# A change to a kernel

A Trainium2 kernel in raw Bass. Each change is traced through the code before it is run; then its result is given, and at the end why.

## The inputs

From the reference program:

~~~python
D_MODEL = 1024
BATCH = 1
SEQ = 1024
DEPTH = 1
DEC_BATCH = 8
DEC_SEQ = 1
PAST_LEN = 8192
PAGE_SIZE = 128
LRU_W = D_MODEL
LRU_HEADS = 16
LRU_BLOCK = LRU_W // LRU_HEADS
LRU_C = 8.0
CONV_W = 4
SSD_INNER = D_MODEL
SSD_HEADS = 16
SSD_HEAD_DIM = SSD_INNER // SSD_HEADS
SSD_GROUPS = 2
SSD_STATE = 128
SSD_CHUNK = 128
SSD_CONV_DIM = SSD_INNER + 2 * SSD_GROUPS * SSD_STATE
MIX_W = LRU_W + SSD_INNER
IN_COLS = 2 * LRU_W + SSD_INNER + SSD_CONV_DIM + SSD_HEADS
SPLITS = (LRU_W, 2 * LRU_W, 2 * LRU_W + SSD_INNER, 2 * LRU_W + SSD_INNER + SSD_CONV_DIM)
N_EXPERT_GROUPS = 4
EXPERTS_PER_GROUP = 8
N_EXPERTS = N_EXPERT_GROUPS * EXPERTS_PER_GROUP
TOP_K = 2
D_FF_EXPERT = D_MODEL // 2
MOE_BLOCK = 128
N_MOD = 6
LN_EPS = 1e-5
RMS_EPS = 1e-6
kernel_name = 'hymba_rglru_ssd_hmoe_step'
~~~

The reference program's inputs, by name, type and shape:

~~~text
x_prompt: float32 [1, 1024, 1024]
x_sample: float32 [8, 1, 1024]
c_prompt: float32 [1, 1024]
c_sample: float32 [8, 1024]
state_lru_conv: float32 [1, 8, 3, 1024]
state_lru_h: float32 [1, 8, 1024]
state_ssd_conv: float32 [1, 8, 3, 1536]
state_ssd: float32 [1, 8, 16, 64, 128]
w_ada: float32 [1, 1024, 6144]
b_ada: float32 [1, 6144]
w_in: float32 [1, 1024, 4624]
lru_conv_w: float32 [1, 4, 1024]
lru_conv_b: float32 [1, 1024]
lru_wa: float32 [1, 16, 64, 64]
lru_ba: float32 [1, 16, 64]
lru_wx: float32 [1, 16, 64, 64]
lru_bx: float32 [1, 16, 64]
lru_lambda: float32 [1, 1024]
lru_norm_g: float32 [1, 1024]
ssd_conv_w: float32 [1, 4, 1536]
ssd_conv_b: float32 [1, 1536]
ssd_dt_bias: float32 [1, 16]
ssd_a_log: float32 [1, 16]
ssd_d: float32 [1, 16]
ssd_norm_g: float32 [1, 1024]
w_out: float32 [1, 2048, 1024]
ln1_g: float32 [1, 1024]
ln1_b: float32 [1, 1024]
w_rg: float32 [1, 1024, 4]
b_rg: float32 [1, 4]
w_re: float32 [1, 1024, 32]
b_re: float32 [1, 32]
w_gate: float32 [1, 32, 1024, 512]
w_up: float32 [1, 32, 1024, 512]
w_down: float32 [1, 32, 512, 1024]
ln2_g: float32 [1, 1024]
ln2_b: float32 [1, 1024]
~~~

## The kernel

This version passes the check below. Parts that the changes do not touch are left out, as marked.

~~~python
from contextlib import ExitStack
import numpy as np
import concourse.bass as bass
from concourse import mybir
F32 = mybir.dt.float32
F32R = mybir.dt.float32r
I32 = mybir.dt.int32
U32 = mybir.dt.uint32
ALU = mybir.AluOpType
ACT = mybir.ActivationFunctionType
AX = mybir.AxisListType
P = 128
D = 1024
KT = D // P
SEQ = 1024
NT = SEQ // P
DEC = 8
CONV = 4
HEADS = 16
HD = 64
STATE = 128
XBC = D + 4 * STATE
XT = XBC // P
COL_G, COL_Z, COL_XBC = D, 2 * D, 3 * D
COL_DT = COL_XBC + XBC
NE = 32
NG = 4
EG = NE // NG
FF = 512
CAP = 128
NOV = 16
NMOD = 6
TE = SEQ + DEC * CONV
CH = TE // 3
S0 = SEQ + CONV - 1
ALPHA = 2.0 ** 0.25
LN_EPS = 1e-5
RMS_EPS = 1e-6
LRU_C = 8.0
class Chain:
    def __init__(self, eng, sem, base=0):
        self.eng, self.sem, self.base, self.n = eng, sem, base, 0
    def __call__(self, ins):
        self.n += 1
        ins.then_inc(self.sem, 1)
        self.eng.wait_ge(self.sem, self.base + self.n)
def build_step(nc, x_prompt, x_sample, c_prompt, c_sample, state_lru_conv, state_lru_h, state_ssd_conv,
# ... lines 48 to 53 left out
    def sb(name, shape, dt=F32, scope=None):
        return (scope or ctx).enter_context(nc.sbuf_tensor(name, shape, dt))
    def dram(name, shape, dt=F32):
        return nc.dram_tensor(name, shape, dt, kind="Internal").ap()
    with ctx:
        NTT = NT + 1
        NBLK = NE + NOV
        NO_TOKEN = 4096
# ... lines 62 to 85 left out
        PS = ctx.enter_context(nc.psum_tensor("PS", [P, 8, 512], F32))
        WORDS, SPLIT = 47640, 23936
        BIG = 2 * KT * TE + 4 * D
# ... lines 89 to 104 left out
        Dch = sb("Dch", [P, KT], scope=first)
        def at(off, *dims, parts=P, base=None):
            n = int(np.prod(dims))
            a = base
            if base is None:
                a, off = (arena, off) if off < SPLIT else (upper, off - SPLIT)
            assert off + n <= a.shape[1], (off, dims)
            v = a[0:parts, off:off + n]
            if len(dims) == 2:
                v = v.rearrange("p (a b) -> p a b", a=dims[0])
# ... lines 115 to 125 left out
        DT, DTA, ACS, TOT, CD, DXW = [dtr[:, i, :, :] for i in range(6)]
# ... lines 127 to 133 left out
        BC = at(8448, 4, TE)
# ... lines 135 to 153 left out
        SEG, ER = [at(A0 + 2048 * i, HEADS, P) for i in range(2)]
        zst, ysC, xw, xdt = [at(18816 + 1024 * i, KT, P) for i in range(4)]
        S = [at(12672 + 1024 * i, KT, P) for i in range(2)]
# ... lines 157 to 167 left out
        NS = 6
# ... lines 169 to 174 left out
        EX = at(45184, KT, P, parts=HEADS)
# ... lines 176 to 179 left out
        def sem(name):
            s = nc.alloc_semaphore(name)
            in_first.append(s)
            return s
        out_stored = ctx.enter_context(nc.semaphore("out_stored"))
        wo_loaded = [ctx.enter_context(nc.semaphore(f"wo_loaded{i}")) for i in range(4)]
# ... lines 186 to 292 left out
        with nc.Block() as block:
            @block.sync
            def _(sp):
                sp.dma_start(cin[0:1, :], c_prompt).then_inc(c_loaded, 16)
                sp.dma_start(cin[1:9, :], c_sample).then_inc(c_loaded, 16)
                def load_w(col, b):
                    sp.dma_start(wsl[b], win_t[:, :, bass.ds(col, P)]).then_inc(w_loaded[b], 16)
                def load_late(n):
                    k, chunk = n % KT, 4 * (1 + n // KT)
                    sp.dma_start(late[n % 2], wada_t[:, k, chunk * 512:(chunk + 4) * 512])\
                        .then_inc(late_loaded[n % 2], 16)
                for t in range(0, NT, 2):
                    sp.dma_start(xt[t], x_prompt[0, t * P:(t + 1) * P, :]).then_inc(xt_loaded[t], 16)
                def load_pair(c):
                    for s in range(2):
                        sp.dma_start(pair[c][s], wada_t[:, :, s * D + 256 * c:s * D + 256 * (c + 1)])\
                            .then_inc(pair_loaded[c], 16)
# ... lines 310 to 343 left out
                for j in range(NT):
# ... lines 345 to 349 left out
                    if j > 0:
                        sp.wait_ge(y_mm, j)
                    else:
                        sp.wait_ge(yr_ready, KT)
                        for i in range(NS):
# ... lines 355 to 389 left out
            def _(gp):
# ... lines 391 to 443 left out
                with gp.Fori(0, 4) as i:
                    for b in range(2):
                        gp.wait_ge(xo_ready[b], i + 1)
                        gp.dma_start(x_d[bass.ds(i * 2 + b, 1), :, :].rearrange("a p t -> (a p) t"),
                                     xo[b]).then_inc(xo_stored[b], 16)
                        gp.wait_ge(xo_stored[b], i * 16 + 16)
# ... lines 450 to 452 left out
                def z_out(n):
                    b, i = n % 2, n // 2
                    gp.wait_ge(xo_ready[b], i + 7)
                    gp.dma_start(z_d[n], xo[b]).then_inc(xo_stored[b], 16)
                def s0_in(k):
                    if k >= NS:
                        gp.wait_ge(sn_stored[k % NS], 16 * (k // NS))
                    gp.dma_start(s0[k % NS], s_in[k]).then_inc(s0_loaded[k % NS], 16)
                def sn_out(k):
                    gp.wait_ge(yr_ready, k + 1)
                    gp.dma_start(s_out[k], s0[k % NS]).then_inc(sn_stored[k % NS], 16)
# ... lines 464 to 524 left out
            def copy3(b):
                return PS[:, b:b + 3, 0:CH]
            @block.scalar
            def _(act):
# ... lines 529 to 533 left out
                def xnT_out(t):
                    act.wait_ge(xnT_mm, t + 1)
                    act.activation(uT[:, :, t * P:(t + 1) * P],
                                   PS[:, 2 * (t % 2):2 * (t % 2) + 2, :].rearrange("p a (k t) -> p (a k) t", t=P),
                                   ACT.Copy).then_inc(xnT_ready, 1)
                act.wait_ge(c_zeroed, 2)
                for t in range(NT + 1):
                    rows = P if t < NT else DEC
                    act.wait_ge(var_ready, t + 1)
                    act.activation(lnst[0:rows, t % 2, 14:15], lnst[0:rows, t % 2, 13:14], ACT.Sqrt,
# ... lines 544 to 549 left out
                def conv_tile(b, r, t):
# ... lines 551 to 560 left out
                    act.wait_ge(hist_set[b], r + 1)
                    act.activation(cso[:, bass.ds(t + KT, 1), 0:3].rearrange("p a k -> p (a k)"),
                                   xb2[b][:, SEQ:SEQ + 3], ACT.Copy).then_inc(al, 1)
                    act.activation(cso[:, bass.ds(t + KT, 1), 3:27].rearrange("p a (r k) -> p (a r) k", k=3),
                                   rows[:, :, 1:4], ACT.Copy).then_inc(al, 1)
                    act.wait_ge(al, t * 2 + 2)
# ... lines 567 to 569 left out
                def w_high(b, r, raw=None):
                    act.wait_ge(w_loaded[b], r * 16 + 16)
                    act.wait_ge(proj_mm[b], r)
                    act.activation(wss[b][:, 0, :, :], wsl[b] if raw is None else raw, ACT.Copy).then_inc(wh_ready[b], 1)
                w_high(0, 0)
                for k in range(KT):
# ... lines 576 to 582 left out
                def z_tile(b, i):
                    act.wait_ge(proj_mm[b], i + 7)
                    act.wait_ge(xo_ready[b], i + 6)
                    act.activation(cth[b].rearrange("p (a t) -> p a t", a=3), copy3(3 * b), ACT.Tanh,
                                   scale=0.5).then_inc(cth_ready[b], 1)
# ... lines 588 to 604 left out
                def s_decay(k):
                    act.wait_ge(vector_once, EX_READY)
                    act.wait_ge(s0_loaded[k % NS], 16 * (k // NS) + 16)
                    for n in range(DEC):
                        ins = act.activation(s0[k % NS][:, n, :], s0[k % NS][:, n, :], ACT.Copy,
                                             scale=exd[:, k, DEC + n:DEC + n + 1])
                    ins.then_inc(s_decayed, 1)
# ... lines 612 to 696 left out
            def _(pe):
# ... lines 698 to 703 left out
                def ada(bank, k, w):
                    for g in range(4):
                        mm = pe.matmul(PS[32 * g:32 * g + 32, bank, :], cT[:, k, :], w[:, 512 * g:512 * g + 512],
                                       start=(k == 0), stop=(k == KT - 1))
                    return mm
                def x_turn(t):
                    pe.wait_ge(xn_ready, t + 1)
                    pe.wait_ge(xnT_ready, t - 1) if t > 1 else None
                    for k in range(KT):
                        mm = pe.transpose(PS[:, 2 * (t % 2) + k // 4, P * (k % 4):P * (k % 4) + P],
                                          xt[t][:, k * P:(k + 1) * P], ident[:, :])
                    mm.then_inc(xnT_mm, 1)
# ... lines 716 to 748 left out
                PARTS = ((0, 0), (0, 1), (1, 0))
                def project_split(b, w_round, by_slice=False, half_way=None):
                    pe.wait_ge(wh_ready[b], w_round + 1)
                    pe.wait_ge(wl_ready[b], w_round + 1)
                    for k in range(KT):
                        if half_way is not None and k == KT // 2:
                            half_way()
                        if by_slice and k in (2, 4):
# ... lines 757 to 812 left out
                def expand_heads():
                    pe.wait_ge(vector_once, DCH_READY)
                    for k in range(KT):
                        mm = pe.matmul(PS[:, 6, 16 * k:16 + 16 * k], EX[:, k, :], dcT, start=True, stop=True)
                    mm.then_inc(tensor_once, 1)
# ... lines 818 to 834 left out
                def chunk_products(j):
                    part = slice(j * P, (j + 1) * P)
                    if j > 0:
                        pe.wait_ge(ysc_ready, j)
                    for g in range(2):
                        pe.matmul(PS[:, 6, P * g:P * g + P], BC[:, g, part], BC[:, 2 + g, part], start=True, stop=True)
                    for g in range(2):
                        mm = pe.transpose(PS[:, 7, P * g:P * g + P], BC[:, g, part], ident[:, :])
                    mm.then_inc(cb_mm, 1)
                pe.wait_ge(xo_ready[0], 10)
                pe.wait_ge(vector_once, EX_READY)
                for j in range(NT):
# ... lines 847 to 855 left out
                    if j > 0:
                        pe.wait_ge(thi_ready, j)
                    else:
                        pe.wait_ge(xo_ready[1], 10)
                    project_split(1, j + 10)
# ... lines 861 to 902 left out
            def _(ve):
                step = Chain(ve, vc)
                def log1p_exp_minus(out, x, z, s, s2, q):
                    step(ve.tensor_scalar(s, z, 2.0, None, ALU.add))
                    step(ve.reciprocal(s, s))
                    step(ve.tensor_tensor(s, s, z, ALU.mult))
                    step(ve.tensor_tensor(s2, s, s, ALU.mult))
                    step(ve.tensor_scalar(q, s2, 1.0 / 15, None, ALU.mult))
                    for c in (13, 11, 9, 7, 5, 3):
                        step(ve.scalar_tensor_tensor(out=q, in0=q, scalar=1.0 / c, in1=s2, op0=ALU.add, op1=ALU.mult))
                    step(ve.scalar_tensor_tensor(out=q, in0=q, scalar=1.0, in1=s, op0=ALU.add, op1=ALU.mult))
                    step(ve.tensor_scalar(out, x, 0.0, None, ALU.max))
                    step(ve.scalar_tensor_tensor(out=out, in0=q, scalar=2.0, in1=out, op0=ALU.mult, op1=ALU.add))
# ... lines 916 to 922 left out
                def lam_rates():
                    ve.wait_ge(scalar_once, LAMEXP)
                    log1p_exp_minus(lamv[0], lamv[2], lamv[1], lamv[3], lamv[4], lamv[5])
                    step(ve.tensor_scalar(spl[:, :, 0], lamv[0], LRU_C / 2, None, ALU.mult))
                    step(ve.tensor_scalar(spl[:, :, 1], lamv[0], -LRU_C / 2, None, ALU.mult))
                def x_stats(t, rows):
                    q, d = slice(0, rows), t % 2
                    ve.wait_ge(xt_loaded[t], 16)
                    for h in range(2):
                        ve.bn_stats(lnst[q, d, 6 * h:6 * h + 6], xt[t][:, 512 * h:512 * h + 512]).then_inc(lnst_ready, 1)
                    ve.wait_ge(lnst_ready, 2 * t + 2)
                    ve.bn_aggr(lnst[q, d, 12:14], lnst[q, d, 0:12].rearrange("p (a s) -> p a s", a=2)).then_inc(var_ready, 1)
                def x_norm(t, rows):
                    q, d = slice(0, rows), t % 2
                    ve.wait_ge(std_ready, t + 1)
                    ve.reciprocal(lnst[q, d, 15:16], lnst[q, d, 14:15]).then_inc(rstd_ready, 1)
                    ve.wait_ge(rstd_ready, t + 1)
                    ve.tensor_scalar(xt[t], xt[t], lnst[q, d, 12:13], lnst[q, d, 15:16], ALU.subtract, ALU.mult)\
                        .then_inc(xn_ready, 1)
# ... lines 942 to 948 left out
                def w_low(b, r, raw=None):
                    ve.wait_ge(wh_ready[b], r + 1)
                    ve.tensor_tensor(wss[b][:, 1, :, :], wsl[b] if raw is None else raw, wss[b][:, 0, :, :],
                                     ALU.subtract).then_inc(wl_ready[b], 1)
                ve.wait_ge(tensor_once, PT1_MM)
# ... lines 954 to 983 left out
                def u_low(k):
                    ve.wait_ge(uh_ready, k + 1)
                    ve.tensor_tensor(us[:, 1, k, :], uT[:, k, :], us[:, 0, k, :], ALU.subtract).then_inc(ul_ready, 1)
# ... lines 987 to 1001 left out
                def conv(out, row, cur, st, done):
                    st(ve.tensor_scalar(out, row[:, 0:TE], cur[:, 0:1], cur[:, 4:5], ALU.mult, ALU.add))
                    for k in (1, 2):
                        st(ve.scalar_tensor_tensor(out=out, in0=row[:, k:k + TE], scalar=cur[:, k:k + 1], in1=out,
                                                   op0=ALU.mult, op1=ALU.add))
                    ve.scalar_tensor_tensor(out=out, in0=row[:, 3:3 + TE], scalar=cur[:, 3:4], in1=out,
                                            op0=ALU.mult, op1=ALU.add).then_inc(done, 1)
                def conv_tile(b, r, t, out):
                    ve.tensor_copy(cur2[b][:, :], PT2[:, bass.ds(t, 1), :].rearrange("p a c -> p (a c)"))\
                        .then_inc(cur_ready[b], 1)
                    ve.wait_ge(cur_ready[b], r + 1)
                    ve.wait_ge(hist_set[b], r + 1)
                    ve.wait_ge(al, t * 2 + 2)
                    conv(cacc[b], xb2[b], cur2[b], Chain(ve, vl, t * 3), conv_done[b])
                    ve.wait_ge(conv_done[b], r + 1)
                    ve.wait_ge(cth_ready[b], r + 1)
                    ve.scalar_tensor_tensor(out=out, in0=cth[b], scalar=1.0, in1=cacc[b], op0=ALU.add, op1=ALU.mult)\
                        .then_inc(xo_ready[b], 1)
                ve.wait_ge(uh_ready, KT + 1)
                ve.tensor_tensor(wdts[:, 1, :, :], wdt[:, :, :], wdts[:, 0, :, :], ALU.subtract).then_inc(ul_ready, 1)
                def z_tile(b, i):
                    ve.wait_ge(cth_ready[b], i + 7)
                    ve.wait_ge(xo_stored[b], i * 16 + 64)
                    ve.scalar_tensor_tensor(out=xo[b].rearrange("p (a t) -> p a t", a=3),
                                            in0=cth[b].rearrange("p (a t) -> p a t", a=3), scalar=1.0, in1=copy3(3 * b),
                                            op0=ALU.add, op1=ALU.mult).then_inc(xo_ready[b], 1)
                def mod_out(r):
                    ve.wait_ge(late_mm, KT * r)
                    ve.tensor_tensor(modS[r], PS[:, 5 + r, :], bada4[:, r, :], ALU.add).then_inc(mod_ready, 1)
# ... lines 1031 to 1037 left out
                with ve.Fori(0, 2) as i:
                    for b in range(2):
                        w_low(b, i + 5)
                        conv_tile(b, i + 4, i * 2 + (8 + b),
                                  BC[:, bass.ds(i * 2 + b, 1), :].rearrange("p a t -> p (a t)"))
                w_low(0, 7)
                z_tile(0, 0)
# ... lines 1045 to 1110 left out
                def per_head(x, j):
                    return x[:, j, :].unsqueeze(2)
                def heads(x):
                    return x.rearrange("p k (h q) -> p (k h) q", h=2)
                def mask_products(j):
                    ve.wait_ge(cb_mm, j + 1)
                    ve.tensor_tensor(CBm, PS[:, 6, 0:2 * P].rearrange("p (g l) -> p g l", g=2),
                                     tri[:, :].unsqueeze(1).to_broadcast([P, 2, P]), ALU.mult).then_inc(cbm_ready, 1)
# ... lines 1119 to 1204 left out
        bexp = sb("bexp", [P, NBLK + 1])
        ctl = sb("ctl", [P, 2 * NBLK + 1], I32)
        idxT = sb("idxT", [P, NBLK], I32)
        icur = sb("icur", [P, 1], I32)
# ... lines 1209 to 1214 left out
        lower = sb("lower", [P, 18432], scope=lower_scope)
        lower_scope.close()
        low = sb("low", [P, 18432], F32R)
        arena2 = sb("arena2", [P, 11520])
        def at2(off, *dims, parts=P):
            return at(off, *dims, parts=parts, base=arena2)
        def at3(off, *dims, parts=P):
            return at(off, *dims, parts=parts, base=lower)
        def at4(off, *dims, parts=P):
            return at(off, *dims, parts=parts, base=big_end)
        def split(t, off, *dims):
            return at(off, *dims, base=t)
        WH = [split(low, 2048 + D * i, D) for i in range(2 * KT)]
        WL = [split(big, D * i, D) for i in range(2 * KT)]
        wraw_o = [at(D * i, D, base=wo_raw) for i in range(2 * KT)]
        yraw = [at4(D * i, KT, P) for i in range(3)]
        yl3 = [split(big, 16384 + D * i, KT, P) for i in range(3)]
        yh = [split(low, D * i, KT, P) for i in range(2)]
        ySs = at4(3072, 2 * KT, 32)
        ysum = at4(4096, 2, P)
# ... lines 1235 to 1238 left out
        X = [at2(8192 + 1024 * b, D) for b in range(2)]
# ... lines 1240 to 1251 left out
        wgs, wus = [split(big, 8192 * i, 2, KT, FF) for i in range(2)]
        xs, hs = split(big, 16384, 2, KT, P), split(big, 18432, 2, FF // P, P)
        wds = split(low, 0, 2, FF // P, D)
        wg, wu, wd = at3(8192, KT, FF), at3(12288, KT, FF), at2(R0, FF // P, D)
        xg, yo = at2(2048, D), at2(1024, D)
        hth, hb = at2(0, FF), at2(512, FF)
        gate2, ln2g, ln2b = at3(17408, D), at2(10240, D), at4(3072, D)
        RING = 4
# ... lines 1260 to 1264 left out
        def sem(name):
            return ctx.enter_context(nc.semaphore("late_" + name))
# ... lines 1267 to 1302 left out
        down_mm = sem("down_mm")
        xg_loaded = sem("xg_loaded")
        yo_stored = sem("yo_stored")
        f_loaded = [sem(f"f_loaded{s}") for s in range(RING)]
# ... lines 1307 to 1356 left out
        ROWIDX_MADE, XG_ZEROED, AM_READY, PLACES_READY = 1, 2, 4, 5
        SSD, LRU = 1, 0
        ORDER = [0, 1, 2, 3, NT, 4, 5, 6, 7]
        POS = {t: q for q, t in enumerate(ORDER)}
        QD = POS[NT]
        def rows_of(q):
            return DEC if q == QD else P
        def first_row(q):
            return ORDER[q] * P
        def half_done(eng, h):
            eng.wait_ge(pb_mm if h % 2 else pa_mm, POS[h // 2] + 1)
        with nc.Block() as block:
            @block.sync
            def _(sp):
                def load_half(h):
                    s, t = 1 - h % 2, h // 2
                    if h >= 3:
                        half_done(sp, h - 3)
                    sp.dma_start(yraw[h % 3], y_d[s * KT:(s + 1) * KT, :, t * P:(t + 1) * P].rearrange("k p t -> p k t"))\
                        .then_inc(y_loaded[h % 3], 16)
                def load_x(q):
                    if q >= 2:
                        sp.wait_ge(v_ready, q - 1)
                        sp.wait_ge(xp1_stored[q % 2], 16 * (q // 2))
                    if q == QD:
                        sp.dma_start(X[q % 2][0:DEC, :], x_sample[:, 0, :]).then_inc(xr_loaded[q % 2], 16)
                    else:
                        sp.dma_start(X[q % 2], x_prompt[0, first_row(q):first_row(q) + P, :]).then_inc(xr_loaded[q % 2], 16)
                wo_t = w_out[0].rearrange("(s k p) n -> s p k n", s=2, p=P)
# ... lines 1386 to 1391 left out
                for dst, src in ((gate1, mod_d[0:1, 2 * D:3 * D]), (ln1g, ln1_g), (ln1b, ln1_b),
                                 (sc2, mod_d[0:1, 4 * D:5 * D]), (sh2, mod_d[0:1, 3 * D:4 * D])):
                    sp.dma_start(dst, src.to_broadcast([P, D])).then_inc(rows1_loaded, 16)
                    if dst is gate1:
                        load_x(0)
                load_x(1)
# ... lines 1398 to 1401 left out
                def load(dst, src, e, rows, done):
                    sp.dma_start(dst, src[0, bass.ds(e, 1), :, :].rearrange("a (p c) f -> (a p) c f", c=rows))\
                        .then_inc(done, 16)
                for q in range(NTT - 1):
# ... lines 1406 to 1416 left out
                load(wd, w_down, 0, FF // P, wd_loaded)
                n_extra = sp.value_load(ctl[0:1, 2 * NBLK:2 * NBLK + 1], min_val=0, max_val=NOV)
                n_extra = sp.value_load(ctl[0:1, 2 * NBLK:2 * NBLK + 1], min_val=0, max_val=NOV)
                def next_weights(e, part):
                    expert = sp.value_load(ctl[0:1, bass.ds(e + 1, 1)], min_val=0, max_val=NE - 1)
                    new = sp.value_load(ctl[0:1, bass.ds(e + (NBLK + 1), 1)], min_val=0, max_val=1)
                    for dst, src, rows, done, split in part:
                        with sp.If(new > 0):
                            sp.wait_ge(split, e + 1)
                            load(dst, src, expert, rows, done)
                        with sp.If(new < 1):
                            sp.wait_ge(split, e + 1)
                            sp.sem_inc(done, 16)
                GATE_UP = ((wg, w_gate, KT, wg_loaded, gl_ready), (wu, w_up, KT, wu_loaded, ul_ready))
                DOWN = ((wd, w_down, FF // P, wd_loaded, dl_ready),)
# ... lines 1432 to 1445 left out
                def load_f(t, rows):
                    for a in range(2):
                        row = a * (SEQ + DEC) + t * P
                        sp.dma_start(f12[t % RING][a][0:rows, :], f_d[row:row + rows, :])\
                            .then_inc(f_loaded[t % RING], 16)
# ... lines 1451 to 1455 left out
                for t in range(NTT):
                    if t + RING < NTT:
                        sp.wait_ge(fin_ready, t + 1)
                        load_f(t + RING, P if t + RING < NT else DEC)
                    if t > 0:
                        sp.wait_ge(y_ready, t)
# ... lines 1462 to 1467 left out
            def _(gp):
# ... lines 1469 to 1499 left out
                gp.wait_ge(v_stored, 16 * NTT)
                n_extra = gp.value_load(ctl[0:1, 2 * NBLK:2 * NBLK + 1], min_val=0, max_val=NOV)
                def gather(e):
                    gp.tensor_copy(icur[:, :], idxT[:, bass.ds(e, 1)]).then_inc(icur_ready, 1)
                    gp.wait_ge(icur_ready, e + 1)
                    gp.sem_inc(pool_gate, 1)
                    gp.indirect_dma_start(xg, None, v_d, bass.IndirectOffsetOnAxis(ap=icur[:, :], axis=0),
                                          bounds_check=SEQ + DEC - 1, oob_is_err=False)\
                        .then_inc(xg_loaded, 16)
                def next_gather(e):
                    gp.wait_ge(xg_loaded, e * 16)
                    gp.wait_ge(eT_mm, e)
                    gp.sem_inc(pool_gate, 1)
                    gather(e)
                def scatter(e):
                    gp.wait_ge(yo_ready, e + 1)
                    gp.sem_inc(pool_gate, 1)
                    gp.tensor_copy(scur[:, :], idxS[:, bass.ds(e, 1)]).then_inc(scur_ready, 1)
                    gp.wait_ge(scur_ready, e + 1)
                    gp.sem_inc(pool_gate, 1)
                    gp.indirect_dma_start(f_d, bass.IndirectOffsetOnAxis(ap=scur[:, :], axis=0), yo, None,
                                          bounds_check=2 * (SEQ + DEC) - 1, oob_is_err=False)\
                        .then_inc(yo_stored, 16)
# ... lines 1523 to 1533 left out
            def _(act):
                def wo_high(i):
                    act.wait_ge(wo_loaded[i // 4], 16)
                    col = 9 if i < KT else 8
                    act.activation(WH[i], wraw_o[i], ACT.Copy, scale=PT1[:, i % KT, col:col + 1]).then_inc(wh_ready, 1)
                def y_high(h):
                    act.wait_ge(y_loaded[h % 3], 16 * (h // 3) + 16)
                    if h >= 2:
                        half_done(act, h - 2)
                    act.activation(yh[h % 2], yraw[h % 3], ACT.Copy).then_inc(yh_ready, 1)
                def y_square(h):
                    act.wait_ge(y_loaded[h % 3], 16 * (h // 3) + 16)
                    act.wait_ge(ysum_ready, h)
                    act.activation(ysq, yraw[h % 3], ACT.Square).then_inc(ysq_ready, 1)
                def rms_root(q):
                    act.wait_ge(ssq_mm, q + 1)
                    if q >= 2:
                        act.wait_ge(pb_read, q - 1)
                    n = 1 if q == QD else 2
                    act.activation(rs[q % 2][:, 0:n], PS[:, 4, 0:n], ACT.Sqrt, scale=1.0 / D, bias=reps[:, :])\
                        .then_inc(rsq_ready, 1)
                def pa_out(q):
                    act.wait_ge(pa_mm, q + 1)
                    act.wait_ge(rs_ready, q + 1)
                    if q == QD:
                        act.activation(dpart, PS[:, 0, :], ACT.Copy, scale=rs[q % 2][:, 0:1]).then_inc(pa_read, 1)
                        return
                    if q == QD + 1:
                        act.wait_ge(v_ready, q)
                    act.wait_ge(xr_used, q)
                    act.activation(O.rearrange("p (a n) -> p a n", a=2), PS[:, 0:2, :], ACT.Copy,
                                   scale=rs[q % 2][:, 0:1]).then_inc(pa_read, 1)
                def norm_root(q, a):
                    r = rows_of(q)
                    act.wait_ge(lnv_ready, 2 * q + a + 1)
                    act.activation(rstd[0:r, :], mv[0:r, 1:2], ACT.Sqrt, bias=eps[0:r, :]).then_inc(lns_ready, 1)
                def v_out(q):
                    r = rows_of(q)
                    act.wait_ge(vt_mm, q + 1)
                    act.wait_ge(lg_mm, q)
                    act.activation(vT[:, :, 0:r], PS[:, 6:8, :].rearrange("p a (k t) -> p (a k) t", t=P)[:, :, 0:r],
                                   ACT.Copy).then_inc(vT_ready, 1)
# ... lines 1576 to 1595 left out
                for q in range(1, NTT):
# ... lines 1597 to 1603 left out
                    if q == QD:
                        pa_out(q)
                        norm_root(q - 1, 1)
                    else:
                        if q == QD + 1:
                            v_out(QD - 1)
                        else:
                            pa_out(q)
                            norm_root(q - 1, 1)
# ... lines 1613 to 1632 left out
                def is_new(e):
                    return act.value_load(ctl[0:1, bass.ds(e + NBLK, 1)], min_val=0, max_val=1)
                def high(new, e, src, loaded, used, part, done):
                    def make():
                        act.wait_ge(loaded, e * 16 + 16)
                        act.wait_ge(used, e)
                        act.activation(part, src, ACT.Copy).then_inc(done, 1)
                    if new is None:
                        make()
                        return
# ... lines 1643 to 1647 left out
                def gate_high(e, new=None):
                    high(new, e, wg, wg_loaded, gate_mm, wgs[:, 0, :, :], gh_ready)
                def up_high(e, new=None):
                    high(new, e, wu, wu_loaded, up_mm, wus[:, 0, :, :], uh_ready)
                def down_high(e, new=None):
                    high(new, e, wd, wd_loaded, down_mm, wds[:, 0, :, :], dh_ready)
                def x_high(e):
                    act.wait_ge(eT_mm, e + 1)
                    act.activation(xs[:, 0, :, :], PS[:, 0:2, :].rearrange("p a (k t) -> p (a k) t", t=P), ACT.Copy)\
                        .then_inc(xh_ready, 1)
                def half_tanh(e):
                    act.wait_ge(gate_mm, e + 1)
                    act.wait_ge(h_ready, e)
                    act.activation(hth, PS[:, 2, :], ACT.Tanh, scale=0.5).then_inc(hth_ready, 1)
                def y_out(e):
                    act.wait_ge(down_mm, e + 1)
                    act.wait_ge(yo_stored, e * 16)
                    act.activation(yo, PS[:, 5:7, :].rearrange("p a n -> p (a n)"), ACT.Copy).then_inc(yo_ready, 1)
# ... lines 1666 to 1668 left out
                act.wait_ge(vector_once, CTL_READY)
                n_extra = act.value_load(ctl[0:1, 2 * NBLK:2 * NBLK + 1], min_val=0, max_val=NOV)
                x_high(0)
                half_tanh(0)
# ... lines 1673 to 1688 left out
                def diagonals(t):
                    for a in range(2):
                        act.activation(dg[t % RING][a], ident[:, :], ACT.Copy, scale=gat[:, a, t:t + 1])\
                            .then_inc(diag_ready, 1)
# ... lines 1693 to 1696 left out
                for t in range(NTT):
                    rows = P if t < NT else DEC
                    act.wait_ge(fvar_ready, t + 1)
                    act.activation(sd2[t % 2][0:rows, 0:1], mv2[t % 2][0:rows, 1:2], ACT.Sqrt, bias=eps[0:rows, :])\
# ... lines 1701 to 1705 left out
            def _(pe):
                def out_slab(q, h, k):
                    s = 1 - h % 2
                    i, bank = (k if s == SSD else KT + k), 2 * (h % 2)
                    if q == 0:
                        pe.wait_ge(wh_ready, i + 1)
# ... lines 1712 to 1719 left out
                def square_sums(q):
                    pe.wait_ge(rsq_ready, q)
                    if q == QD:
                        pe.wait_ge(ysds_ready, 2)
                        mm = pe.matmul(PS[:, 4, 0:1], ysD4.rearrange("p s n r -> p (s n r)"), ones[:, 0:1],
                                       start=True, stop=True)
                    else:
                        pe.wait_ge(ysum_ready, 2 * ORDER[q] + 2)
                        for a in range(2):
                            mm = pe.matmul(PS[:, 4, a:a + 1], ysum[:, a, :], ones[:, 0:1], start=True, stop=True)
                    mm.then_inc(ssq_mm, 1)
                def v_turn(q):
                    r = rows_of(q)
                    pe.wait_ge(v_ready, q + 1)
                    pe.wait_ge(vT_ready, q)
                    for k in range(KT):
                        mm = pe.transpose(PS[:, 6 + k // 4, P * (k % 4):P * (k % 4) + r],
                                          V[0:r, k * P:(k + 1) * P], ident[0:r, 0:r])
                    mm.then_inc(vt_mm, 1)
                def logits(q):
                    r = rows_of(q)
                    pe.wait_ge(vT_ready, q + 1)
                    for k in range(KT):
                        mm = pe.matmul(PS[0:r, 5, ORDER[q] * 36:ORDER[q] * 36 + 36], vT[:, k, 0:r], wr[:, k, :],
                                       start=(k == 0), stop=(k == KT - 1))
                    mm.then_inc(lg_mm, 1)
                PARTS = ((0, 0), (0, 1), (1, 0))
                TURNS = {(1, 1, 6): 0, (2, 1, 6): 1, (3, 1, 6): 2, (QD + 1, 0, 6): 3, (QD + 2, 0, 2): 4,
                         (6, 1, 6): 5, (7, 1, 6): 6, (8, 1, 6): 7}
                LOGITS = {(2, 1, 0): 0, (3, 1, 0): 1, (QD + 1, 1, 4): 3, (QD + 2, 1, 0): 4, (7, 1, 0): 5, (8, 1, 0): 6}
                def out_tile(q):
                    t = ORDER[q]
                    for half in range(2):
                        h = 2 * t + half
                        pe.wait_ge(yh_ready, h + 1)
                        pe.wait_ge(yl_ready, h + 1)
                        pe.wait_ge(pb_read if half else pa_read, q)
                        for k in range(KT):
                            if half == 0 and k == (6 if q == 0 else 2):
                                square_sums(q)
                            if (q, half, k) in LOGITS:
# ... lines 1761 to 1763 left out
                            mm = out_slab(q, h, k)
                        mm.then_inc(pb_mm if half else pa_mm, 1)
                def out_decode(q):
                    pe.wait_ge(ysdh_ready, 1)
# ... lines 1768 to 1774 left out
                                mm = pe.matmul(PS[32 * g:32 * g + 32, 0, :], ySs[:, s * KT + k, :],
                                               w[:, 512 * n:512 * n + 512],
                                               start=(k == 0 and b == 0), stop=(k == KT - 1 and b == 1))
                    mm.then_inc(pa_mm, 1)
                    logits(q - 2)
                    pe.wait_ge(sel_made, 1)
                    pe.wait_ge(pa_read, q + 1)
                    pe.wait_ge(pb_read, q)
                    for n in range(2):
                        mm = pe.matmul(PS[0:DEC, 2 + n, :], sel[:, n, :], dpart, start=True, stop=True)
                    mm.then_inc(pb_mm, 1)
                for q in range(NTT):
                    if q == 2:
                        pe.wait_ge(wr_loaded, 64)
                    if q == QD:
                        out_decode(q)
                    else:
                        out_tile(q)
                logits(NTT - 2)
                v_turn(NTT - 1)
                logits(NTT - 1)
                pe.wait_ge(gpsimd_once, AM_READY)
                pe.wait_ge(vector_once, RANK_READY)
                A = gtmp[2].rearrange("p t e -> p (t e)")
                pe.matmul(PS[:, 0, 0:NE * NTT], tri[:, :], A, start=True, stop=True)
                pe.matmul(PS[:, 1, 0:NE * NTT], ones[:, :], A, start=True, stop=True).then_inc(tensor_once, 1)
                pe.wait_ge(vector_once, APART_READY)
                for n in range(2 * NTT):
                    mm = pe.matmul(PS[:, 2, 0:NBLK], inrow[:, n, :], intok[:, n, :], start=(n == 0), stop=(n == 2 * NTT - 1))
                mm.then_inc(tensor_once, 1)
                pe.wait_ge(gpsimd_once, PLACES_READY)
                for n in range(2 * NTT):
                    mm = pe.matmul(PS[:, 7, 0:NBLK], inrow[:, n, :], inblk[:, n, :], start=(n == 0), stop=(n == 2 * NTT - 1))
                mm.then_inc(tensor_once, 1)
                def x_turn(e):
                    pe.wait_ge(xg_loaded, e * 16 + 16)
                    pe.wait_ge(xh_ready, e)
                    pe.wait_ge(xl_ready, e)
                    for c in range(KT):
                        mm = pe.transpose(PS[:, c // 4, P * (c % 4):P * (c % 4) + P], xg[:, c::KT], ident[:, :])
                    mm.then_inc(eT_mm, 1)
                def gate_or_up(bank, w, done):
                    for c in range(KT):
                        for i, j in PARTS:
                            mm = pe.matmul(PS[:, bank, :], xs[:, i, c, :], w[:, j, c, :],
                                           start=(c == 0 and (i, j) == PARTS[0]),
                                           stop=(c == KT - 1 and (i, j) == PARTS[-1]))
                    mm.then_inc(done, 1)
                def gate(e):
                    pe.wait_ge(xh_ready, e + 1)
                    pe.wait_ge(xl_ready, e + 1)
                    pe.wait_ge(gh_ready, e + 1)
                    pe.wait_ge(gl_ready, e + 1)
                    pe.wait_ge(h_ready, e)
                    gate_or_up(2, wgs, gate_mm)
                def up(e):
                    pe.wait_ge(uh_ready, e + 1)
                    pe.wait_ge(ul_ready, e + 1)
                    gate_or_up(3, wus, up_mm)
                def h_turn(e):
                    pe.wait_ge(h_ready, e + 1)
                    pe.wait_ge(hT_ready, e)
                    for c in range(FF // P):
                        mm = pe.transpose(PS[:, 4, P * c:P * c + P], hb[:, c::FF // P], ident[:, :])
                    mm.then_inc(hT_mm, 1)
                def down(e):
                    pe.wait_ge(dh_ready, e + 1)
                    pe.wait_ge(dl_ready, e + 1)
                    pe.wait_ge(hT_ready, e + 1)
                    pe.wait_ge(yo_ready, e)
                    for c in range(FF // P):
                        for i, j in PARTS:
                            for n in range(2):
                                mm = pe.matmul(PS[:, 5 + n, :], hs[:, i, c, :], wds[:, j, c, 512 * n:512 * n + 512],
                                               start=(c == 0 and (i, j) == PARTS[0]),
                                               stop=(c == FF // P - 1 and (i, j) == PARTS[-1]))
                    mm.then_inc(down_mm, 1)
                pe.wait_ge(vector_once, CTL_READY)
                n_extra = pe.value_load(ctl[0:1, 2 * NBLK:2 * NBLK + 1], min_val=0, max_val=NOV)
                x_turn(0)
                gate(0)
                up(0)
                x_turn(1)
                with pe.Fori(0, n_extra + (NE - 2)) as i:
                    gate(i + 1)
                    h_turn(i)
                    up(i + 1)
                    x_turn(i + 2)
                    down(i)
                gate(n_extra + (NE - 1))
                h_turn(n_extra + (NE - 2))
                up(n_extra + (NE - 1))
                down(n_extra + (NE - 2))
                h_turn(n_extra + (NE - 1))
                down(n_extra + (NE - 1))
                pe.wait_ge(yo_ready, n_extra + NE)
                def f_sum(t, rows):
                    s = t % RING
                    pe.wait_ge(diag_ready, 2 * t + 2)
                    pe.wait_ge(f_loaded[s], 32 * (t // RING + 1))
                    if t >= RING:
                        pe.wait_ge(fsum_read, t - RING + 1)
                    for n in range(2):
                        for a in range(2):
                            mm = pe.matmul(PS[0:rows, 2 * s + n, :], dg[s][a][0:rows, 0:rows],
                                           f12[s][a][0:rows, 512 * n:512 * n + 512], start=(a == 0), stop=(a == 1))
                    mm.then_inc(fsum_mm, 1)
                for t in range(NT):
                    f_sum(t, P)
                f_sum(NT, DEC)
            @block.vector
            def _(ve):
                step = Chain(ve, vc)
                def wo_low(i):
                    ve.wait_ge(wh_ready, i + 1)
                    col = 9 if i < KT else 8
                    ve.scalar_tensor_tensor(out=WL[i], in0=wraw_o[i], scalar=PT1[:, i % KT, col:col + 1], in1=WH[i],
                                            op0=ALU.mult, op1=ALU.subtract).then_inc(wl_ready, 1)
                def y_low(h):
                    ve.wait_ge(yh_ready, h + 1)
                    ve.wait_ge(ysq_ready, h + 1)
                    ve.tensor_tensor(yl3[h % 3], yraw[h % 3], yh[h % 2], ALU.subtract).then_inc(yl_ready, 1)
                def y_sum(h):
                    ve.wait_ge(ysq_ready, h + 1)
                    if h >= 2:
                        ve.wait_ge(ssq_mm, POS[h // 2 - 1] + 1)
                    ve.tensor_reduce(ysum[:, h % 2, :], ysq.rearrange("p k t -> p t k"), AX.X, ALU.add)\
                        .then_inc(ysum_ready, 1)
                def rms_rstd(q):
                    n = 1 if q == QD else 2
                    ve.wait_ge(rsq_ready, q + 1)
                    ve.reciprocal(rs[q % 2][:, 0:n], rs[q % 2][:, 0:n]).then_inc(rs_ready, 1)
                def add_halves(q):
                    r = rows_of(q)
                    o2 = O[0:r, :].rearrange("p (a n) -> p a n", a=2)
                    ve.wait_ge(pb_mm, q + 1)
                    if q == QD:
                        ve.wait_ge(drow_loaded, 16)
                        ve.tensor_tensor(o2, PS[0:r, 2:4, :], o2, ALU.mult).then_inc(pb_read, 1)
                        ve.wait_ge(pb_read, q + 1)
                        return
                    ve.wait_ge(pa_read, q + 1)
                    ve.scalar_tensor_tensor(out=o2, in0=PS[:, 2:4, :], scalar=rs[q % 2][:, 1:2], in1=o2,
                                            op0=ALU.mult, op1=ALU.add).then_inc(pb_read, 1)
                    ve.wait_ge(pb_read, q + 1)
                row = Chain(ve, fl)
                def stats(x, r):
                    for h in range(2):
                        row(ve.bn_stats(stat[0:r, 6 * h:6 * h + 6], x[0:r, 512 * h:512 * h + 512]))
                    ve.bn_aggr(mv[0:r, :], stat[0:r, :].rearrange("p (a s) -> p a s", a=2)).then_inc(lnv_ready, 1)
                def residual(q):
                    r, x = rows_of(q), X[q % 2]
                    if q != QD:
                        ve.wait_ge(rows1_loaded, 80)
                        row(ve.tensor_tensor(O[0:r, :], O[0:r, :], gate1, ALU.mult))
                    ve.wait_ge(xr_loaded[q % 2], 16 * (q // 2) + 16)
                    ve.scalar_tensor_tensor(out=x[0:r, :], in0=x[0:r, :], scalar=ALPHA, in1=O[0:r, :],
                                            op0=ALU.mult, op1=ALU.add).then_inc(xr_used, 1)
                    ve.wait_ge(xr_used, q + 1)
                    stats(x, r)
                def norms(q):
# ... lines 1936 to 1946 left out
                    if q == QD:
                        ve.wait_ge(drow_loaded, 48)
                    else:
                        ve.wait_ge(v_stored, 16 * q)
                        ve.wait_ge(vt_mm, q)
                    row(ve.scalar_tensor_tensor(out=V[0:r, :], in0=x[0:r, :], scalar=mv[0:r, 0:1],
                                                in1=(V if q == QD else sc2)[0:r, :], op0=ALU.subtract, op1=ALU.mult))
                    ve.wait_ge(lns_ready, 2 * q + 2)
                    row(ve.reciprocal(rstd[0:r, :], rstd[0:r, :]))
                    ve.scalar_tensor_tensor(out=V[0:r, :], in0=V[0:r, :], scalar=rstd[0:r, :],
                                            in1=(O if q == QD else sh2)[0:r, :], op0=ALU.mult, op1=ALU.add)\
                        .then_inc(v_ready, 1)
                for i in range(2):
# ... lines 1960 to 2007 left out
                def first_of_max(x, n, top, tmp, red, out):
                    wide = lambda a: a.unsqueeze(2).to_broadcast([P, NTT, n])
                    step(ve.tensor_reduce(top, x, AX.X, ALU.max))
                    step(ve.tensor_tensor(tmp, x, wide(top), ALU.is_equal))
                    step(ve.tensor_tensor(tmp, tmp, desc[:, EG - n:EG].unsqueeze(1).to_broadcast([P, NTT, n]), ALU.mult))
                    step(ve.tensor_reduce(red, tmp, AX.X, ALU.max))
                    step(ve.tensor_tensor(out, tmp, wide(red), ALU.is_equal))
# ... lines 2015 to 2041 left out
                tot = gtmp[3]
                rank, off, ovm = gtmp[4], gtmp[5], gtmp[6]
                step(ve.tensor_copy(tot, PS[:, 1, 0:NE * NTT].rearrange("p (t e) -> p t e", e=NE)))
                step(ve.memset(off[:, 0, :], 0.0))
                for t in range(NT):
                    step(ve.tensor_tensor(off[:, t + 1, :], off[:, t, :], tot[:, t, :], ALU.add))
                n_e, nov, bend, bstart, onesE, _ = [cnt[:, i, :] for i in range(6)]
                step(ve.tensor_tensor(n_e, off[:, NT, :], tot[:, NT, :], ALU.add))
                step(ve.tensor_tensor(rank, off, PS[:, 0, 0:NE * NTT].rearrange("p (t e) -> p t e", e=NE), ALU.add))
                MORE = (SEQ + DEC - 1) // CAP
                full = ge[:, 0:MORE, 0:NE]
# ... lines 2053 to 2087 left out
                step(ve.tensor_scalar(bexp[:, 1:NBLK + 1], bexp[:, 1:NBLK + 1], float(NE - 1), None, ALU.min))
                step(ve.tensor_copy(ctl[:, 0:NBLK], bexp[:, 1:NBLK + 1]))
                step(ve.tensor_tensor(ctl[:, NBLK:2 * NBLK], bexp[:, 1:NBLK + 1], bexp[:, 0:NBLK], ALU.is_gt))
                ve.tensor_scalar(ctl[:, 2 * NBLK:2 * NBLK + 1], bend[:, NE - 1:NE], -float(NE), None, ALU.add)\
                    .then_inc(vector_once, 1)
                ve.wait_ge(tensor_once, TOKT_MM)
                ve.tensor_scalar(idxT[:, :], PS[:, 2, 0:NBLK], float(NO_TOKEN), None, ALU.add).then_inc(vector_once, 1)
                def is_new(e):
                    return ve.value_load(ctl[0:1, bass.ds(e + NBLK, 1)], min_val=0, max_val=1)
                def low(new, e, src, high, used, whole, part, done):
                    def make():
                        ve.wait_ge(high, e + 1)
                        ve.wait_ge(used, e)
                        ve.tensor_tensor(part, src, whole, ALU.subtract).then_inc(done, 1)
                    if new is None:
                        make()
                        return
# ... lines 2105 to 2109 left out
                def gate_low(e, new=None):
                    low(new, e, wg, gh_ready, gate_mm, wgs[:, 0, :, :], wgs[:, 1, :, :], gl_ready)
                def up_low(e, new=None):
                    low(new, e, wu, uh_ready, up_mm, wus[:, 0, :, :], wus[:, 1, :, :], ul_ready)
                def down_low(e, new=None):
                    low(new, e, wd, dh_ready, down_mm, wds[:, 0, :, :], wds[:, 1, :, :], dl_ready)
                def x_low(e):
                    ve.wait_ge(eT_mm, e + 1)
                    ve.wait_ge(xh_ready, e + 1)
                    ve.tensor_tensor(xs[:, 1, :, :], PS[:, 0:2, :].rearrange("p a (k t) -> p (a k) t", t=P),
                                     xs[:, 0, :, :], ALU.subtract).then_inc(xl_ready, 1)
                def h_out(e):
                    ve.wait_ge(hth_ready, e + 1)
                    ve.scalar_tensor_tensor(out=hth, in0=hth, scalar=1.0, in1=PS[:, 2, :], op0=ALU.add, op1=ALU.mult)\
                        .then_inc(h1_ready, 1)
                    ve.wait_ge(h1_ready, e + 1)
                    ve.wait_ge(up_mm, e + 1)
                    ve.wait_ge(hT_mm, e)
                    ve.scalar_tensor_tensor(out=hb, in0=hth, scalar=0.5, in1=PS[:, 3, :], op0=ALU.mult, op1=ALU.mult)\
                        .then_inc(h_ready, 1)
                def h_parts(e):
                    ve.wait_ge(hT_mm, e + 1)
                    turned = PS[:, 4, :].rearrange("p (c t) -> p c t", t=P)
                    ve.tensor_copy(hs[:, 0, :, :], turned).then_inc(hh_ready, 1)
                    ve.wait_ge(hh_ready, e + 1)
                    ve.tensor_tensor(hs[:, 1, :, :], turned, hs[:, 0, :, :], ALU.subtract).then_inc(hT_ready, 1)
                ve.wait_ge(vector_once, CTL_READY)
                n_extra = ve.value_load(ctl[0:1, 2 * NBLK:2 * NBLK + 1], min_val=0, max_val=NOV)
                gate_low(0)
                ve.wait_ge(tensor_once, TOKS_MM)
# ... lines 2140 to 2161 left out
                def combine(t, rows):
# ... lines 2163 to 2166 left out
                    ve.tensor_tensor(part.rearrange("p (a n) -> p a n", a=2), PS[q, 2 * s:2 * s + 2, :],
                                     (gate2 if t < NT else gate2d)[q, :].rearrange("p (a n) -> p a n", a=2),
                                     ALU.mult).then_inc(fsum_read, 1)
                    ve.wait_ge(fsum_read, t + 1)
# ... lines 2171 to 2178 left out
                def finish(t, rows):
                    q, d = slice(0, rows), t % 2
                    x = xf[t][q, :]
                    ve.wait_ge(fvar_ready, t + 1)
                    ve.scalar_tensor_tensor(out=x, in0=x, scalar=mv2[d][q, 0:1], in1=ln2g[q, :],
                                            op0=ALU.subtract, op1=ALU.mult).then_inc(fc_ready, 1)
                    ve.wait_ge(fstd_ready, t + 1)
                    ve.reciprocal(sd2[d][q, 1:2], sd2[d][q, 0:1]).then_inc(frec_ready, 1)
                    ve.wait_ge(fc_ready, t + 1)
                    ve.wait_ge(frec_ready, t + 1)
                    ve.scalar_tensor_tensor(out=x, in0=x, scalar=sd2[d][q, 1:2], in1=ln2b[q, :],
                                            op0=ALU.mult, op1=ALU.add).then_inc(y_ready, 1)
# ... lines 2191 to 2198 left out
_INS = ['x_prompt', 'x_sample', 'c_prompt', 'c_sample', 'state_lru_conv', 'state_lru_h', 'state_ssd_conv',
# ... lines 2200 to 2203 left out
_OUTS = [('y_prompt', (1, SEQ, D)), ('y_sample', (DEC, 1, D)),
# ... lines 2205 to 2208 left out
def kernel(**inputs):
# ... lines 2210 to 2215 left out
    for name in _INS:
        a = _np.ascontiguousarray(inputs[name])
        arrays[f"in_{name}_dram"] = a
        args.append(nc.dram_tensor(f"in_{name}_dram", a.shape, _mybir.dt.from_np(a.dtype), kind="ExternalInput").ap())
    for name, shape in _OUTS:
        args.append(nc.dram_tensor(f"out_{name}_dram", shape, _mybir.dt.float32, kind="ExternalOutput").ap())
# ... lines 2222 to 2225 left out
~~~

## The check

Each version is built for the chip and then run in the instruction-level simulator with its race detector on. The run must end, and the outputs must be finite and agree with the reference within bounds. A version can fail by a data race, a semaphore race, a deadlock, NaN or inf, wrong values, a read of memory that it has not written, or a refusal by the build. The simulator fills memory that was never written with NaN and refuses most reads of bytes that still belong to an earlier tile.

## Change 1, to the kernel above

~~~diff
--- before.py
+++ after.py
@@ -1837,7 +1837,7 @@
                     for c in range(FF // P):
                         mm = pe.transpose(PS[:, 4, P * c:P * c + P], hb[:, c::FF // P], ident[:, :])
                     mm.then_inc(hT_mm, 1)
-                def down(e):
+                def down(e, dyn=None):
                     pe.wait_ge(dh_ready, e + 1)
                     pe.wait_ge(dl_ready, e + 1)
                     pe.wait_ge(hT_ready, e + 1)
@@ -1845,7 +1845,7 @@
                     for c in range(FF // P):
                         for i, j in PARTS:
                             for n in range(2):
-                                mm = pe.matmul(PS[:, 5 + n, :], hs[:, i, c, :], wds[:, j, c, 512 * n:512 * n + 512],
+                                mm = pe.matmul(PS[:, 5 + n, :], hs[:, i, c, :], wds[:, j, c, 512 * n:512 * n + 512] if dyn is None else low[:, bass.ds(dyn * 1 + (j * 4096 + c * 1024 + n * 512), 512)],
                                                start=(c == 0 and (i, j) == PARTS[0]),
                                                stop=(c == FF // P - 1 and (i, j) == PARTS[-1]))
                     mm.then_inc(down_mm, 1)
@@ -1860,7 +1860,9 @@
                     h_turn(i)
                     up(i + 1)
                     x_turn(i + 2)
-                    down(i)
+                    off = pe.value_load(ctl[0:1, bass.ds(i + NBLK, 1)], min_val=0, max_val=1)
+                    pe.wait_ge(xg_loaded, off * 0 + 16)
+                    down(i, off)
                 gate(n_extra + (NE - 1))
                 h_turn(n_extra + (NE - 2))
                 up(n_extra + (NE - 1))
~~~

### Trace

1. The diff, hunk by hunk.
 - `def down(e, dyn=None)`: a new optional argument; no memory is touched.
 - The matmul's moving operand: with `dyn` given, `low[:, bass.ds(dyn * 1 + (j * 4096 + c * 1024 + n * 512), 512)]` replaces `wds[:, j, c, 512 * n:512 * n + 512]`. Stationary `hs`, PSUM banks 5 and 6, and the flags stay.
 - In the PE loop: `off = pe.value_load(ctl[0:1, bass.ds(i + NBLK, 1)], ...)`, a wait on `xg_loaded` at `off * 0 + 16`, then `down(i, off)`.

2. Do the static parts of the new address match the old? `wds = split(low, 0, 2, FF // P, D)` is `low` from word 0 with dims 2, 4, 1024. Element (j, c, 512n) is j*4096 + c*1024 + 512n. The expression is equal to that when `dyn` is 0. Dtype is F32R either way, from `low = sb("low", [P, 18432], F32R)`. Shape is [128, 512] both ways.

3. What value does `off` hold? `ctl[:, NBLK:2 * NBLK]` is written by `tensor_tensor(..., bexp[:, 1:NBLK + 1], bexp[:, 0:NBLK], ALU.is_gt)`: 1 where block e's expert index exceeds its predecessor's, else 0. Index `i + NBLK` is the flag of block i, the same one `is_new(e)` loads. It is not a constant zero.

4. First trip, i = 0: flag 0 compares bexp[1] with bexp[0]. Block 0's expert is 0, as `load(wd, w_down, 0, ...)` shows; bexp[0]'s writer is left out. Trip i = 1: block 1. There are 1032 tokens with TOP_K 2, so 2064 rows over 32 experts, about 64 each with CAP 128. `n_extra + NE` counts blocks; each expert appears to own at least one block, since the trip count is n_extra + 30 and the tail adds two. So block 1 is expert 1 unless expert 0 overflows, and its flag is 1. Most trips have flag 1; only an overflow block repeats the expert and has 0.

5. With `off` = 1, which words are read? For j=0, c=0, n=0: `low[:, 1:513]` rather than `low[:, 0:512]`. For n=1: 513 to 1024, so the last word is the first of c=1. Every output column m receives the weight of column m+1; column 1023 receives column 0 of the next c. The largest read is 1 + 4096 + 3072 + 512 + 512 = 8193 words: word 8192 is one past `wds`.

6. Is word 8192 of `low` in bounds, written and ordered? `low` has 18432 words, so it is in bounds. Earlier `WH` used `split(low, 2048 + D * i, D)` for i up to 15, i.e. words 2048 to 18431, written by `wo_high`. Word 8192 therefore holds finite `WH[6]` data from well before, which the PE itself consumed. No printed MoE tile in `low` beyond `wds` covers it; `wgs`, `wus`, `xs` and `hs` are in `big`. No uninitialised read or race arises there.

7. Are the other shifted reads ordered? They lie in `wds[:, 0]` and `wds[:, 1]`. `down` waits `dh_ready` and `dl_ready` at e + 1 first; the writer's next round waits `down_mm` at e + 1. The words are complete and guarded whatever the shift.

8. Is the value load ordered after the writer of `ctl`? `pe.wait_ge(vector_once, CTL_READY)` precedes `n_extra = pe.value_load(ctl[...])` on PE. The flags are written before the `n_extra` cell on the chained vector steps, so the load sees them. The index at the last trip, n_extra + 29 + 48, is at most 93 of 97 columns. The range min 0, max 1 fits.

9. Can `pe.wait_ge(xg_loaded, off * 0 + 16)` stall or race? The threshold is 16. PE's `x_turn(0)` already waited `xg_loaded` at 16, and `x_turn(i + 2)` waited at i*16 + 48. It passes at once. A partial count is not decisive here, since larger counts were already awaited.

10. Would the build refuse it? A register-held start for a moving operand in whole F32R elements stays 4-byte aligned; the SBUF rule asks for element alignment. The offset range is 0 to 1 plus a constant, within 18432. The kernel already uses dynamic slices elsewhere, such as `BC[:, bass.ds(i * 2 + b, 1), :]`, though that one is a vector output. Whether a moving operand with a register offset meets a builder limit is not stated in the Trainium skill; a four-byte shift meets no printed rule. An odd word start for F32R is likewise not forbidden there.

11. Is the damage large enough to see? Expert outputs in blocks 0 to n_extra + 29 with a true flag are shifted by one column before `y_out` copies banks 5 and 6 to `yo`, scattered to `f_d`. Adjacent weight columns are unrelated, so nearly all those rows are wrong. The later layer norm does not undo a column shift. Values remain finite.

12. Weighing: ordering, bounds and initialisation all hold; the expert flag used as a one-word offset misaligns the down weights for almost every expert, on any schedule. The expected failure is wrong values; a builder refusal of the dynamic operand is the lesser possibility.

Verdict before the run: it gives wrong values (chance of passing: 4 in 100).

### Result

The version failed with a data race.

~~~text
RaceCondition: Single-core race (core 0)
READ(low) without proper synchronization with prior op WRITE(lower) that updates late_wg_loaded to 48, but this READ only waited on late_wg_loaded >= 32 since its last clear or decrement (16 increments before that are not counted). The prior op is SDMA packets on HWDGE queue of SP (qSPDynamicHW) engines 0,1,2,3,4,5,6,7,8,9,10,11,12,13,14,15 (#184 on engine 0).
Prior Instruction I-6360 :  SP DMACopy out=[dt.float32@lower_set+8192:[[18432, 128], [1, 4096]], R64[SP_bcreg0_lo:SP_bcreg0_hi]] in=[dt.float32@in_w_gate_dram_set:R[SP_tmp_6358][[4096, 128], [1, 4096]], R64[SP_bcreg0_lo:SP_bcreg0_hi]] queue=qSPDynamicHW mode=Copy oob_is_err=True cce_op=AluOpType.bypass single_packet=False ant_dge_precooked=True  update:S[late_wg_loaded]+=16
Current Instruction I-8738 :  PE Matmult out=[dt.float32@PS_set+3072:[[4096, 128], [1, 512]]] in=[dt.float32r@low_set:R[PE_tmp_8736][[18432, 128], [1, 512]], dt.float32r@big_set+18816:[[20992, 128], [1, 128]]] start_tensor_calc=False stop_tensor_calc=False tile_size=(128, 128) tile_position=(0, 0) 
~~~

## Trying a fix

The PE read of `low` conflicts with the SP load into `lower` at 8192, words 8192 to 12287, which raises `late_wg_loaded` to 48. `lower_scope.close()` precedes `low`'s allocation, so the two overlap, likely from word 0; `wg` starts at word 8192. The named matmul has `PS_set+3072` (bank 6, n=1) and `big_set+18816` (hs i=0, c=3). With j=1 its span starts at 7680; the flag 1 in `dyn * 1` makes it 7681 to 8192, one word into `wg`. In trip 0, `gate(1)` covers the load to 32, while the next load needs only `gl_ready` at 2, not `down(0)`. Step 6 overlooked this alias. The repair must keep each span inside `wds`; a longer wait would leave the weights shifted. The `xg_loaded` line already multiplies by zero.

~~~diff
--- before.py
+++ after.py
@@ -1846,5 +1846,5 @@
                         for i, j in PARTS:
                             for n in range(2):
-                                mm = pe.matmul(PS[:, 5 + n, :], hs[:, i, c, :], wds[:, j, c, 512 * n:512 * n + 512] if dyn is None else low[:, bass.ds(dyn * 1 + (j * 4096 + c * 1024 + n * 512), 512)],
+                                mm = pe.matmul(PS[:, 5 + n, :], hs[:, i, c, :], wds[:, j, c, 512 * n:512 * n + 512] if dyn is None else low[:, bass.ds(dyn * 0 + (j * 4096 + c * 1024 + n * 512), 512)],
                                                start=(c == 0 and (i, j) == PARTS[0]),
                                                stop=(c == FF // P - 1 and (i, j) == PARTS[-1]))
~~~

With factor 0 every offset equals that of `wds`, and the last span ends at word 8191, below `wg`. The waits on `dh_ready`, `dl_ready` and the writers' waits on `down_mm` then order the reads as before, and the column shift disappears as well. The remaining risk is how the builder treats a zero product inside `bass.ds`; the same form already built in the `xg_loaded` wait. A pass is likely. Chance of passing: 91 in 100.

The patched version passed the check.

The pass confirms that with a zero product the race and the shift are both absent. The count of 32 in the message places the read in trip 0; the flag of 1 there is not traced to its source, since the writer of `bexp[0]` is left out. The patched version was not run on a chip. The patch cures the fault and adds no wait. It gives up the flag's effect on the address; `off` is still loaded. No other printed place needs mending.

## Why change 1 failed

The deciding rule, from the message, is that a read must be ordered against every writer of its bytes, whatever tensor names them. Before the change, `wds` ended at word 8191, so `down` needed no order with the gate loads. A chip would be harmed: the Trainium skill's page on DMA gives the completion semaphore as the ordering, so a changing gate weight could enter the sum (not run).

The trace in hindsight. Step 6 failed. It took the decisive word, 8192, from step 5, then closed with "No uninitialised read or race arises there", having looked only for tiles made on `low` and `big`. It assumed distinct names mean distinct bytes and that `WH[6]` data still sat there. The printed `lower_scope.close()` and `wg` from `at3` pointed to the owner, and the message confirms it.

Step 7 looked only at words inside `wds`. Step 5's "column 1023 receives column 0 of the next c" fails at the end of each half: j=0, c=3 gets the start of j=1, and j=1, c=3 gets the `wg` word. Of step 12's "ordering, bounds and initialisation all hold", the ordering falls with step 6; word 8192 is inside `low`. The shift remains a real second fault by the code, though the run stopped first; the patched version lacks it.

To carry over. When a register offset can carry a read past its view, find every tensor at that address, including those allocated in a scope closed before the buffer was made, and check the order with their writers, DMA loads among them.
